# A change to a kernel

A Trainium2 kernel in raw Bass. Each change is traced through the code before it is run; then its result is given, and at the end why.

## The inputs

From the reference program:

~~~python
D_MODEL = 1024
BATCH = 1
SEQ = 256
DEPTH = 1
CHUNK = 64
PLE_DIM = 256
HEAD_DIM = 64
SWA_HEADS = 8
SWA_KV_HEADS = 2
SWA_GROUP = SWA_HEADS // SWA_KV_HEADS
WINDOW = 128
SWA_BLOCK = WINDOW
FOX_HEADS = 8
FOX_BLOCK = 128
D_FF = 4 * D_MODEL
N_BRANCH = 2
RMS_EPS = 1e-6
SWA_Q = SWA_HEADS * HEAD_DIM
SWA_KV = SWA_KV_HEADS * HEAD_DIM
FOX_W = FOX_HEADS * HEAD_DIM
GATE_W = N_BRANCH * D_MODEL
SPLIT_POINTS = tuple(np.cumsum([SWA_Q, SWA_KV, SWA_KV, FOX_W, FOX_W, FOX_W, FOX_HEADS]).tolist())
D_IN = SPLIT_POINTS[-1] + GATE_W
N_HEADS_A = 8
HEAD_DIM_A = 64
ROT_DIM = HEAD_DIM_A // 4
ROPE_THETA = 500000.0
N_HEADS_IDX = 8
HEAD_DIM_IDX = 64
TOPK_MAX = 256
Q_BLOCK = 128
N_HEADS_R = 4
HEAD_DIM_RK = 128
HEAD_DIM_RV = 256
RET_CHUNK = 128
RET_THETA = 10000.0
D_FF_2 = 2816
NORM_EPS = 1e-6
NEG = -1e30
D_IN_2 = sum(SPLIT_SIZES)
_drawn_inputs = setup_inputs
def setup_inputs(seed=0):
    out = dict(first_inputs(seed))
    for name, value in second_inputs(seed + 1).items():
        if name != "x":
            out[name + "_2"] = value
    return out
def setup_inputs(seed=0):
    import zlib
    import numpy as np
    out = dict(_drawn_inputs(seed))
    spreads = {}
    factors = {'g_mix': 6.805,
     'swa_sinks': 8.0,
     'g_mlp': 3.138,
     'g_ple': 132.809,
     'g_final': 2.716,
     'b_ada_2': 4.975,
     'norm1_w_2': 8.0,
     'gn_w_2': 8.0,
     'norm2_w_2': 8.0,
     'final_norm_w_2': 24.104}
    for name, (base, spread) in spreads.items():
        noise = np.random.default_rng([zlib.crc32(name.encode()), seed]).standard_normal(out[name].shape)
        drawn = base * np.exp(spread * noise) if base else spread * noise
        out[name] = __import__('jax').numpy.asarray(drawn.astype(out[name].dtype))
    for name, factor in factors.items():
        out[name] = (out[name] * factor).astype(out[name].dtype)
    return out
~~~

## The kernel

This version passes the check below. Parts that the changes do not touch are left out, as marked.

~~~python
from contextlib import ExitStack
import numpy as np
import concourse.bass as bass
from concourse import mybir
P = 128
F32 = mybir.dt.float32
F32R = mybir.dt.float32r
BF16 = mybir.dt.bfloat16
ALU = mybir.AluOpType
ACT = mybir.ActivationFunctionType
AX = mybir.AxisListType
SEQ = 256
TILES = SEQ // P
D = 1024
KT = D // P
HD = 64
# ... lines 17 to 23 stand in the diff
D_FF_2 = 2816
R_HEADS = 4
# ... lines 26 to 28 left out
KEYS = P + SEQ
TILE_KEYS = [(0, P), (P, KEYS)]
RAW = 8
# ... lines 32 to 35 left out
SQUARE = [(half, kp) for k0 in (0, 2) for half in (0, 1) for kp in (k0, k0 + 1)]
V_GMIX, V_GMLP, V_GPLE, V_NORM1, V_NORM2, V_GN, V_BADA, V_C = 0, 8, 16, 24, 32, 40, 48, 96
V_ROWS = 104
C_IDENT = 0
C_SWA = 128
C_CAUSAL = C_SWA + KEYS
C_UPPER = C_CAUSAL + KEYS
# ... lines 43 to 47 left out
C_COLS = C_SLOPE + HEADS // 2
# ... lines 49 to 55 left out
        chunk = a // 64 - k // 64
# ... lines 57 to 60 left out
    for dim, theta, c0, s0 in ((16, 500000.0, C_COS_A, C_SIN_A), (R_DK, 10000.0, C_COS_R, C_SIN_R)):
# ... lines 62 to 76 left out
SIGNALS = {
# ... lines 78 to 82 left out
    "ada_in0": "w_ada piece 0", "ada_in1": "w_ada piece 1", "ada_in2": "w_ada piece 2", "ada_in3": "w_ada piece 3",
    "ada_rows_in": "the modulation's rows, 128 columns a partition", "stored": "parts of the output written",
# ... lines 85 to 91 stand in the diff
    "squares": "ACT: sums of squares", "ms_done": "DVE: mean squares", "rstd_done": "Pool: rstd", "rstd_id": "DVE: diag(rstd), a tile of rows each",
    "half_done": "DVE: rstd / 2", "nr8_done": "DVE: -rstd / 8", "h_done": "DVE: quarters of the residual",
    "hg_done": "DVE: quarters of residual * g_final", "y_ready": "DVE: the blocks' outputs (2, then 4)",
# ... lines 95 to 101 stand in the diff
    "index_done": "PE: index heads' products", "index_relu": "ACT: their relu", "index_sum": "DVE: heads added", "selected": "DVE: mask of the selected keys",
    "kq_done": "PE: keys by queries", "decayed": "DVE: times the decay", "av_done": "PE: heads' outputs", "gvar": "DVE: variance + eps",
# ... lines 104 to 108 left out
    "pp0_done": "ACT: bank 0 of p's projection copied", "pg_exp": "ACT: tanh of the embedding's gate",
    "c_tanh": "ACT: tanh(c / 2)", "silu_now": "DVE: this tile's silu(c)", "ada_used": "DVE: pieces of w_ada summed",
# ... lines 111 to 117 stand in the diff
    def __init__(self):
        self.slot, self.landed, self.loads = [], [], []
        self.count = [0] * RAW
    def add(self, loads, slot=None):
# ... lines 122 to 133 left out
def build(nc, x, p, g_mix, w_in, b_forget, swa_sinks, w_br_swa, w_br_fox, w_mix_out, g_mlp, w_ff1, w_ff2,
# ... lines 135 to 142 left out
    st = Stream()
    CH1 = [[(0, 0, 512)], [(0, 512, 256), (256, 1792, 256)], [(0, 768, 512)], [(0, 1280, 512)], [(0, 2048, 264)]]\
        + [[(0, 2312 + 512 * i, 512)] for i in range(4)]
    for parts in CH1:
        for kp in range(4):
# ... lines 148 to 150 left out
        for half in range(2):
# ... lines 152 to 154 left out
    for half, kp in SQUARE:
        st.add([(0, 512, pair(w_mix_out[0], kp, 512 * half, 512))])
    U_FF = len(st.slot)
    for kp in range(4):
# ... lines 159 to 162 left out
        for kp in range(4):
# ... lines 164 to 173 left out
    for half in range(2):
        for kp in range(4):
# ... lines 176 to 179 left out
        for kp in range(4):
            st.add([(0, n, pair(w_in_2, kp, c, n))])
    U_BR2 = len(st.slot)
    for half in range(2):
        for kp in range(2):
            st.add([(0, 512, pair(w_attn_proj_2, kp, 512 * half, 512))])
    U_RP = len(st.slot)
    for half in range(2):
        for kp in range(4):
            st.add([(0, 512, pair(w_ret_proj_2, kp, 512 * half, 512))])
    U_WO = len(st.slot)
    for half, kp in SQUARE:
        st.add([(0, 512, pair(w_out_2, kp, 512 * half, 512))])
    U_FN = len(st.slot)
# ... lines 194 to 212 left out
    with ExitStack() as ctx:
        def sb(name, shape, dt=F32):
            return ctx.enter_context(nc.sbuf_tensor(name, shape, dt))
        sems = {name: ctx.enter_context(nc.semaphore(name)) for name in SIGNALS}
        def sem(name):
            return sems[name]
        raw = sb("raw", [P, RAW, 2, 512])
        w_hi = sb("w_hi", [P, SPLIT, 2, 512], F32R)
        w_lo = sb("w_lo", [P, SPLIT, 2, 512], F32R)
        xT = sb("xT", [P, KT, 2, SEQ], F32R)
# ... lines 223 to 226 left out
        nat = sb("nat", [P, 2, TILES, 512])
        junk = sb("junk", [P, 512], BF16)
        cst = sb("cst", [P, C_COLS])
        rstd_id = sb("rstd_id", [P, TILES, P])
# ... lines 231 to 238 stand in the diff
        small = sb("small", [P, 768])
        gate_b = sb("gate_b", [P, 2, D])
        Z = sb("Z", [P, 16768])
        ones = ones_r[:, :].bitcast(F32)
        ident = cst[:, C_IDENT:C_IDENT + P]
        causal = cst[:, C_CAUSAL:C_CAUSAL + KEYS]
        distance = cst[:, C_SWA:C_SWA + KEYS]
        upper = cst[:, C_UPPER:C_UPPER + P]
        at = [0]
        def sm(n):
            at[0] += n
            assert at[0] <= 768
            return small[:, at[0] - n:at[0]]
        rstd = sm(14).rearrange("p (k t) -> p k t", t=2)
# ... lines 253 to 259 stand in the diff
        half_rstd = sm(4).rearrange("p (k t) -> p k t", t=2)
        sink = sm(8)
        nsink = sm(8)
# ... lines 263 to 265 left out
        rden = sm(48).rearrange("p (n t) -> p n t", t=2)
# ... lines 267 to 273 stand in the diff
        ada_col = sm(32)
# ... lines 275 to 277 left out
        gate_a2 = sm(8)
# ... lines 279 to 283 left out
        def z(c0, *dims):
            n = int(np.prod(dims))
            assert c0 + n <= Z.shape[1]
            v = Z[:, c0:c0 + n]
            if len(dims) == 2:
                v = v.rearrange("p (a b) -> p a b", a=dims[0])
            if len(dims) == 3:
                v = v.rearrange("p (a b c) -> p a b c", a=dims[0], b=dims[1])
            assert len(dims) <= 3
            return v
# ... lines 294 to 298 left out
        qbT = z(4224, 4, SEQ)
# ... lines 300 to 305 stand in the diff
        pg = z(8 * D, TILES, D)
# ... lines 307 to 323 left out
        temp = z(15232, 3, 512)
        temp2 = z(5888, 3, 512)
        grow2 = z(10752, D)
        ffn_gate = z(0, 2, 2 * 256)
        ffn_hid = z(1024, 2, 2 * 256)
# ... lines 329 to 331 left out
        B = ctx.enter_context(nc.psum_tensor("B", [P, 8, 512], F32))
        landed = [ctx.enter_context(nc.semaphore(f"landed{i}")) for i in range(RAW)]
        hi_done, lo_done, units_used = sem("hi_done"), sem("lo_done"), sem("units_used")
# ... lines 335 to 338 left out
        def _(sp):
# ... lines 340 to 373 left out
            with sp.Fori(0, (FN_CHUNKS - 1) // 2) as i:
                for q in range(12):
# ... lines 376 to 378 left out
                    if e < 4:
                        for d, w in ((0, w_ffn_gate_2), (256, w_ffn_up_2)):
                            src = w.rearrange("(k p) n -> p k n", p=P)[:, 2 * e:2 * e + 2, bass.ds(i * 512 + 256 * j0, 256)]
                            sp.dma_start(raw[:, st.slot[u], :, d:d + 256], src).then_inc(landed[st.slot[u]], 16)
                    else:
                        src = w_ffn_down_2.rearrange("(k p) (h n) -> p k h n", p=P, n=512)[
                            :, bass.ds(i * 4 + (2 * (j0 - 1) + e - 4), 1), :, :].rearrange("p k h n -> p (k h) n")
# ... lines 386 to 396 stand in the diff
            def root(k, n=1, t0=0, t1=TILES):
                roots[0] += 1
                pool.wait_ge(sem("ms_done"), roots[0])
                nc.gpsimd.tensor_tensor(rstd[:, k:k + n, t0:t1], ms[:, k:k + n, t0:t1], neg_half[:, :, t0:t1][:, 0:n], ALU.pow)\
                    .then_inc(sem("rstd_done"), 1)
# ... lines 402 to 408 left out
            pool.dma_start(sink, swa_sinks.partition_broadcast(P).rearrange("p a n -> p (a n)")).then_inc(sem("sinks_in"), 16)
            pool.dma_start(bf, b_forget.partition_broadcast(P).rearrange("p a n -> p (a n)")).then_inc(sem("forget_in"), 16)
            pool.wait_ge(sem("neg_half"), 1)
# ... lines 412 to 417 stand in the diff
            wa = w_ada_2.rearrange("(k p) n -> p k n", p=P)
# ... lines 419 to 427 left out
            for i, v in enumerate((2, 5)):
                part = ada_acc[0:1, v * D:(v + 1) * D]
# ... lines 430 to 440 left out
                        .then_inc(sem("gate_b_in"), 16)
            pool.wait_ge(sem("y_ready"), TILES)
            pool.wait_ge(sem("ada_rows_in"), 32)
            pool.wait_ge(sem("gate_b_in"), 256)
# ... lines 445 to 453 left out
            pool.dma_start(grow2, final_norm_w_2[None, :].partition_broadcast(P).rearrange("p a n -> p (a n)")).then_inc(sem("grow2_in"), 16)
# ... lines 455 to 457 left out
        @block.scalar
# ... lines 459 to 465 stand in the diff
            def split_to(u_last):
                for u in range(done[0], u_last + 1):
                    split_hi(u, spans(u), st.landed[u], u - SPLIT + 1 if u >= SPLIT else None)
                done[0] = max(done[0], u_last + 1)
# ... lines 470 to 485 left out
            squared_so_far = [0]
            def squares(k, half, ready, count, src=None, tiles=range(TILES)):
# ... lines 488 to 492 left out
                        act.wait_ge(sem("squares"), squared_so_far[0])
                    nc.scalar.activation(junk[:, :], src[:, t, 512 * half:512 * half + 512], ACT.Square, scale=D ** -0.5,
                                         accum_out=sq[:, k, half, t:t + 1]).then_inc(sem("squares"), 1)
# ... lines 496 to 568 left out
            for n in range(2 * HEADS + 4):
# ... lines 570 to 579 left out
                if n == 0:
                    act.wait_ge(sem("f_logit"), 1)
                    nc.scalar.activation(fa, fz, ACT.Abs).then_inc(sem("f_act"), 1)
                    act.wait_ge(sem("f_act"), 1)
                    nc.scalar.activation(fa, fa, ACT.Exp, scale=-1.0).then_inc(sem("f_act"), 1)
                    act.wait_ge(sem("f_act"), 2)
# ... lines 586 to 592 stand in the diff
                    head_exp(n, n < HEADS)
# ... lines 594 to 606 left out
                squares(1, half, sem("h_done"), 2 * half + 1)
# ... lines 608 to 671 left out
                    squares(3, half, sem("h_done"), 9 + 2 * half, tiles=(t,))
# ... lines 673 to 676 left out
                squares(2, half, sem("h_done"), 2 * half + 5)
# ... lines 678 to 697 left out
            def modulate(bank, kt0, a, b, buf, pairs=(0, 1)):
                if 0 in pairs:
                    act.wait_ge(sem("wt_done"), wt[0] + 1)
                    wt[0] += 1
                    modulated[0] += 1
                    if modulated[0] > 3:
                        act.wait_ge(sem("affine_lo"), 2 * (modulated[0] - 3))
                v = buf[:, (modulated[0] - 1) % 3, :]
                for pair in pairs:
                    for kk in (2 * pair, 2 * pair + 1):
                        k = kt0 + kk
                        m = nc.scalar.activation(v[:, kk * P:(kk + 1) * P], B[:, bank, kk * P:(kk + 1) * P], ACT.Identity,
                                                 scale=a[:, k:k + 1], bias=b[:, k:k + 1])
                    m.then_inc(sem("affine"), 1)
# ... lines 712 to 719 left out
            for q in range(60):
# ... lines 721 to 765 left out
                if q >= 47 and (q - 47) % 3 == 0 and (q - 47) // 3 < R_HEADS:
# ... lines 767 to 770 left out
                    for t in range(TILES):
                        last = nc.scalar.activation(nat[:, i % 2, t, 0:R_DV], B[:, 6 + i % 2, t * R_DV:(t + 1) * R_DV], ACT.Identity,
                                                    scale=grstd[:, i, t:t + 1], bias=gshift[:, i, t:t + 1])
# ... lines 774 to 781 left out
            for half in range(2):
                squares(5, half, sem("h_done"), 13 + half, tiles=(0,))
# ... lines 784 to 794 stand in the diff
            def ffn_hi(par, count):
                act.wait_ge(sem("ffn_hid"), count)
                nc.scalar.activation(sT_hi[:, 2 * par:2 * par + 2, :], ffn_hid[:, par, :].rearrange("p (k n) -> p k n", k=2),
                                     ACT.Copy).then_inc(sem("ffn_hi"), 1)
            def ffn_minor(par, count, used):
# ... lines 800 to 804 left out
                        .then_inc(sem("ffn_minor"), 1)
            def ffn_tanh(par, sums):
                act.wait_ge(sem("ffn_sums"), sums)
                nc.scalar.activation(ffn_act[:, par, :], ffn_gate[:, par, :], ACT.Tanh, scale=0.5).then_inc(sem("ffn_tanh"), 1)
# ... lines 809 to 812 left out
            def ffn_two_chunks(i, last):
# ... lines 814 to 817 left out
                        act.wait_ge(sem("down_gated"), i * 4 + {4: 1, 5: 2, 10: 3, 11: 4, 12: 5, 13: 6}[q])
# ... lines 819 to 822 left out
                for half in range(2):
# ... lines 824 to 829 left out
                    ffn_hi(1 - half, i * 2 + (half + 2))
# ... lines 831 to 847 stand in the diff
            chain = [0]
            def link(ins):
                chain[0] += 1
                ins.then_inc(sem("dve_chain"), 1)
                dve.wait_ge(sem("dve_chain"), chain[0])
            def split_to(u_last):
                for u in range(done[0], u_last + 1):
                    dve.wait_ge(hi_done, u + 1)
                    n = spans(u)
                    nc.vector.tensor_tensor(w_lo[:, u % SPLIT, :, 0:n], raw[:, st.slot[u], :, 0:n],
                                            w_hi[:, u % SPLIT, :, 0:n].bitcast(F32), ALU.subtract).then_inc(lo_done, 1)
                done[0] = max(done[0], u_last + 1)
# ... lines 860 to 874 left out
            def mean_square_of(k, t, count):
                dve.wait_ge(sem("squares"), count)
                nc.vector.scalar_tensor_tensor(ms[:, k, t:t + 1], sq[:, k, 0, t:t + 1], EPS, sq[:, k, 1, t:t + 1], ALU.add,
                                               ALU.add).then_inc(sem("ms_done"), 1)
            def mean_square(k, count):
                dve.wait_ge(sem("squares"), count)
# ... lines 881 to 904 left out
            def head_min(n, table, slope=1.0, floor=BIG):
                dve.wait_ge(sem("scores_done"), n + 1)
                if n >= 2:
                    dve.wait_ge(sem("pt_done"), n - 1)
                for t, (k0, k1) in enumerate(TILE_KEYS):
                    last = nc.vector.tensor_tensor_reduce(prob[:, n % 2, k0:k1], B[:, 4 + n % 2, k0:k1], table[:, k0:k1], slope, floor,
                                                          ALU.add, ALU.min, rmin[:, n, t:t + 1])
                last.then_inc(sem("rmin_done"), 1)
# ... lines 913 to 920 left out
            def head_out_lo(m, kt):
# ... lines 922 to 932 stand in the diff
                dve.wait_ge(upper_half, 1)
                nc.vector.tensor_tensor(w_lo[:, 0, kk, :], raw[:, 0, kk, :], w_hi[:, 0, kk, :].bitcast(F32),
                                        ALU.subtract).then_inc(lower_half, 1)
                if kk == 0:
                    for k, (x_upper, x_lower) in enumerate(((sem("x_hi"), sem("x_lo")), (sem("wt_hi"), sem("wt_lo")))):
# ... lines 938 to 952 left out
            mean_square(0, 4).then_inc(sem("ms_done"), 1)
            dve.wait_ge(sem("rstd_done"), 1)
            nc.vector.tensor_scalar(half_rstd[:, 0, :], rstd[:, 0, :], 0.5, None, ALU.mult).then_inc(sem("half_done"), 1)
# ... lines 956 to 975 stand in the diff
                    copy_T_halves(1, ka_pad, (4,), 2, 1)
# ... lines 977 to 984 left out
            last.then_inc(sem("f_logit"), 1)
# ... lines 986 to 1007 stand in the diff
                    nc.vector.scalar_tensor_tensor(v, v, 1.0, B[:, bank + t, :], ALU.add, ALU.mult).then_inc(sem("gated"), 1)
            def merge(half, count):
                for t in range(TILES):
                    dve.wait_ge(sem("gated"), count + t + 1)
# ... lines 1012 to 1015 left out
                nc.vector.scalar_tensor_tensor(v, B[:, bank, :], factor, v, ALU.mult, ALU.add).then_inc(sem("h_done"), 1)
# ... lines 1017 to 1055 left out
            mean_square(1, 8).then_inc(sem("ms_done"), 1)
# ... lines 1057 to 1096 left out
            dve.wait_ge(sem("rstd_done"), 2)
# ... lines 1098 to 1112 left out
                    nc.vector.scalar_tensor_tensor(hv, v, 0.5, hv, ALU.mult, ALU.add).then_inc(sem("h_done"), 1)
                    dve.wait_ge(sem("h_done"), 9 + 2 * half + t)
# ... lines 1115 to 1117 left out
            mean_square(2, 12).then_inc(sem("ms_done"), 1)
            split_to(U_PG + 4)
            dve.wait_ge(sem("rstd_done"), 3)
# ... lines 1121 to 1129 left out
                dve.wait_ge(sem("squares"), 17 + 3 * t)
# ... lines 1131 to 1133 left out
                nc.vector.scalar_tensor_tensor(ms[:, 4, one], ms[:, 3, one], EPS, ms[:, 4, one], ALU.mult, ALU.add).then_inc(sem("ms_done"), 1)
            def scaled_identity(k, roots, tiles=range(TILES)):
                dve.wait_ge(sem("rstd_done"), roots)
# ... lines 1137 to 1150 left out
                                            ALU.subtract).then_inc(sem("affine_lo"), 1)
# ... lines 1152 to 1174 left out
                nc.vector.tensor_scalar(h[:, t, :], pg[:, t, :], rstd[:, 3, t:t + 1], None, ALU.mult).then_inc(sem("y_ready"), 1)
# ... lines 1176 to 1286 left out
            def merge2(half, count):
                for t in range(TILES):
# ... lines 1289 to 1312 stand in the diff
            gate_branch2(1, 1, 6)
# ... lines 1314 to 1339 stand in the diff
            split_to(U_FN + 3)
            split_modulated(1, 4, temp2, (1,))
            def ffn_lo(par, count):
                dve.wait_ge(sem("ffn_hi"), count)
                nc.vector.tensor_tensor(sT_lo[:, 2 * par:2 * par + 2, :], ffn_hid[:, par, :].rearrange("p (k n) -> p k n", k=2),
                                        sT_hi[:, 2 * par:2 * par + 2, :].bitcast(F32), ALU.subtract).then_inc(sem("ffn_lo"), 1)
# ... lines 1346 to 1348 left out
                    dve.wait_ge(sem("ffn_minor"), minor + i)
                    nc.vector.tensor_tensor(v, B[:, 2 * i:2 * i + 2, 0:SEQ], v, ALU.add).then_inc(sem("ffn_sums"), 1)
                dve.wait_ge(sem("ffn_tanh"), count)
                a = ffn_act[:, par, :]
                nc.vector.scalar_tensor_tensor(a, a, 1.0, ffn_gate[:, par, :], ALU.add, ALU.mult).then_inc(sem("ffn_silu"), 1)
                dve.wait_ge(sem("ffn_silu"), count)
                nc.vector.tensor_tensor(ffn_hid[:, par, :], ffn_hid[:, par, :], a, ALU.mult).then_inc(sem("ffn_hid"), 1)
# ... lines 1356 to 1368 left out
                    nc.vector.tensor_tensor(v, v, gate_b[:, 1, :].rearrange("p (h n) -> p h n", h=2), ALU.mult).then_inc(sem("down_gated"), 1)
# ... lines 1370 to 1383 left out
            def add_out(t, half, bank, c0=0, n=512):
                v = h[:, t, 512 * half + c0:512 * half + c0 + n]
                nc.vector.tensor_tensor(v, B[:, bank, 0:n], v, ALU.add).then_inc(sem("h_done"), 1)
            def weight_out(i, t, half):
                dve.wait_ge(sem("h_done"), 18 + i)
                nc.vector.tensor_tensor(temp[:, i, :], h[:, t, 512 * half:512 * half + 512], grow2[:, 512 * half:512 * half + 512],
                                        ALU.mult).then_inc(sem("out_weighted"), 1)
            dve.wait_ge(units_used, U_FNE)
            add_out(1, 1, 7)
            dve.wait_ge(sem("grow2_in"), 16)
            for half in range(2):
# ... lines 1395 to 1422 stand in the diff
                nc.tensor.matmul(bank, xh, wh, start=start, stop=False)
# ... lines 1424 to 1434 left out
            def unit_T(u, xh, xl, kt0, banks, first, last):
                s = u % SPLIT
                for i in range(4):
                    bank, c0 = banks[i // 2], SEQ * (i % 2)
                    cols = slice(i * P, (i + 1) * P)
# ... lines 1440 to 1447 left out
            def unit_T2(u, x2, kt0, first, last, sums=None, free=None):
                s = u % SPLIT
                for i in range(4):
                    if free is not None and i % 2 == 0:
                        pe.wait_ge(sem(sums), free + i // 2)
                    cols = slice(i * P, (i + 1) * P)
# ... lines 1454 to 1469 left out
            def unit_T2_first(u, x2, kt0, first):
                s = u % SPLIT
                for i in range(4):
                    cols = slice(i * P, (i + 1) * P)
# ... lines 1474 to 1482 stand in the diff
                                         x2[:, kt0 + kk, :, P:2 * P], start=False, stop=False)
                        m = nc.tensor.matmul(B[:, i, SEQ:2 * SEQ], w_lo[:, s, kk, cols], x2[:, kt0 + kk, 0, :], start=False,
# ... lines 1485 to 1491 stand in the diff
                    rows = slice(t * P, (t + 1) * P)
# ... lines 1493 to 1529 left out
            def pair_scores(n, qT, keys, opens, name):
                for t, (k0, k1) in enumerate(TILE_KEYS):
                    for odd in range(2):
                        rows = slice(odd * HD, (odd + 1) * HD)
                        m = nc.tensor.matmul(B[:, 4 + odd, k0:k1], qT[rows, t * P:(t + 1) * P], keys[odd][rows, 0:k1 - k0],
                                             start=opens, stop=opens or t == 1)
                m.then_inc(sem(name), 2)
# ... lines 1537 to 1539 left out
            pe.wait_ge(sem("ones"), 1)
# ... lines 1541 to 1595 left out
            for n in range(2 * HEADS + 4):
# ... lines 1597 to 1604 left out
                else:
# ... lines 1606 to 1611 left out
                    pe.wait_ge(lo_done, u + 1)
                    unit_pair(u, sT_hi, sT_lo, 2 * (i % 2), ((2, 3), (0, 1))[i // 2], i % 2 == 0, i % 2 == 1)
# ... lines 1614 to 1647 stand in the diff
            for i in range(4):
                u = U_BR + 4 + i
                pe.wait_ge(lo_done, u + 1)
# ... lines 1651 to 1670 left out
                    pe.wait_ge(sem("h_done"), 2)
# ... lines 1672 to 1678 left out
                    pe.wait_ge(sem("h_done"), 4)
# ... lines 1680 to 1704 left out
                pe.wait_ge(sem("h_done"), 6 + 2 * r)
# ... lines 1706 to 1747 left out
                pe.wait_ge(sem("affine_lo"), kp + 1)
# ... lines 1749 to 1751 left out
                pe.wait_ge(sem("affine_lo"), 4 + kp + 1)
                unit_rows(U_IN2 + kp, xT_hi, xT_lo, 2 * kp, 1, 1, kp == 0, kp == 3).then_inc(units_used, 1)
            NAT_T = {10: (4, (6, 7), 2), 11: (5, (6,), 1), 15: (6, (6, 7), 2), 19: (7, (6, 7), 2), 27: (8, (6, 7), 2), 31: (9, (6, 7), 2)}
# ... lines 1755 to 1845 left out
                        pe.wait_ge(sem("h_done"), 14)
# ... lines 1847 to 1857 left out
            for kp in range(4):
                if kp == 3:
                    pe.wait_ge(sem("h_done"), 16)
                    pe.wait_ge(sem("rstd_id"), 4)
                    normed_rows(h, 1, (5, 7))
# ... lines 1863 to 1872 stand in the diff
                        u = U_FNL + 6 * half + e
                        if e == 4:
                            pe.wait_ge(sem("ffn_lo"), i * 2 + (half + 1))
                        pe.wait_ge(lo_done, i * 12 + (u + 1))
# ... lines 1877 to 1885 left out
            pe.wait_ge(sem("ffn_lo"), FN_CHUNKS)
            pe.wait_ge(lo_done, U_FNE + 2)
            for t in range(TILES):
                rows = slice(t * P, (t + 1) * P)
                for half in range(2):
                    own = t == 1 and half == 1
                    for piece in range(2 if own else 1):
                        n = SEQ if own else 2 * SEQ
                        cols = slice(SEQ * piece, SEQ * piece + n)
# ... lines 1895 to 1898 left out
                        m.then_inc(sem("ffn_out"), 1)
# ... lines 1900 to 1912 left out
    tables, decay = constants()
# ... lines 1914 to 1918 left out
~~~

## The check

Each version is built for the chip and then run in the instruction-level simulator with its race detector on. The run must end, and the outputs must be finite and agree with the reference within bounds. A version can fail by a data race, a semaphore race, a deadlock, NaN or inf, wrong values, a read of memory that it has not written, or a refusal by the build. The simulator fills memory that was never written with NaN and refuses most reads of bytes that still belong to an earlier tile.

## Change 1, to the kernel above

~~~diff
--- before.py
+++ after.py
@@ -17,7 +17,6 @@
 HEADS = 8
 EPS = 1e-6
 BIG = 1e30
-LO_ROW = 64
 TAKEN = -3e38
 FAR = float(2.0 ** 100)
 D_FF = 4096
@@ -85,7 +84,7 @@
     "hi_done": "ACT: units' upper halves", "lo_done": "DVE: units' lower halves, the raw slot is free",
     "units_used": "PE: units' products done, the split slot is free", "last_first_tile": "PE: first tile of rows of a stage's last unit",
     "vec_T": "PE: vectors as columns", "vec_done": "ACT: their copies", "ones": "DVE: ones", "zeros": "DVE: zeros under the one-row table",
-    "lf_zero": "DVE: zeros under the forget logs", "tables": "DVE: float32r tables", "nsink": "DVE: minus the sinks",
+    "nsink": "DVE: minus the sinks",
     "neg_half": "Pool: exponent -1/2", "pads_zero": "Pool: zeros beside the heads' keys and values", "dve_chain": "DVE: results that its next instruction reads",
     "wt_done": "PE: banks transposed", "wt_hi": "ACT: their upper halves", "wt_lo": "DVE: their lower halves, the bank is free",
     "affine": "DVE: modulated contraction tiles", "affine_lo": "DVE: lower halves of modulated pairs",
@@ -95,7 +94,7 @@
     "evac": "ACT: chunks out of their banks", "roped": "DVE: chunks rotated", "natT_bank": "PE: banks of transposed q, k",
     "natT_copied": "DVE: chunks of transposed q, k copied",
     "f_logit": "DVE: logits", "f_act": "ACT: steps of ln(1 + exp(-|f|))", "log_f": "DVE: log of the gates",
-    "cum_done": "PE: cumulative sums", "cum_hi": "ACT: their upper halves", "cum_lo": "DVE: their lower halves",
+    "cum_done": "PE: cumulative sums", "cum_out": "ACT: their copy", "cum_stored": "their copy in DRAM", "bias_in": "cumulative sums on all partitions", "bias_table": "Pool: heads' tables, cumulative sums and causal mask",
     "scores_done": "PE: minus scores", "rmin_done": "DVE: row minima", "exp_done": "ACT: exponentials", "probs_done": "DVE: probabilities",
     "pt_done": "PE: probabilities transposed", "pt_copied": "ACT: their copy", "pv_done": "PE: heads' outputs",
     "aT_hi": "ACT: pairs of heads, upper halves", "aT_lo": "DVE: pairs of heads, lower halves",
@@ -111,7 +110,7 @@
     "gate_bias_added": "Pool: gates' bias", "gate_b_in": "gates on all partitions", "gate_sum": "PE: half the gates, summed over the partitions", "gate_rows_out": "ACT: their copy",
     "ada_rows": "PE: shifts and scales summed over the partitions", "ada_rows_out": "ACT: their copy", "ada_cols": "PE: as columns",
     "mod_1": "DVE: columns of the first norm", "mod_2": "DVE: columns of the second norm",
-    "ffn_minor": "ACT: copies of the minor products of a chunk's gate and up part", "ffn_sums": "DVE: a chunk's gate (odd counts) and up part (even) out of their banks", "ffn_tanh": "ACT: tanh(gate / 2)", "ffn_silu": "DVE: twice silu", "ffn_hid": "DVE: twice the hidden units",     "ffn_hi": "ACT: upper halves", "ffn_lo": "DVE: lower halves", "ffn_out": "PE: the output's banks", "down_gated": "DVE: units of w_ffn_down times the gate's columns", "y_scaled": "ACT: a part of the output scaled",
+    "ffn_minor": "ACT: copies of the minor products of a chunk's gate and up part", "ffn_sums": "DVE: a chunk's gate (odd counts) and up part (even) out of their banks", "ffn_tanh": "ACT: tanh(gate / 2)", "ffn_silu": "DVE: twice silu", "ffn_hid": "DVE: twice the hidden units",     "ffn_hi": "ACT: upper halves", "ffn_lo": "DVE: lower halves", "ffn_out": "PE: the output's banks", "out_gated": "DVE: units of w_out times the gate's columns", "down_gated": "DVE: units of w_ffn_down times the gate's columns", "y_scaled": "ACT: parts of the output scaled",
     "out_weighted": "DVE: a part of the residual times final_norm_w_2",
 }
 class Stream:
@@ -231,8 +230,8 @@
         selected = sb("selected", [P, KEYS])
         one_row = sb("one_row", [P, 64])
         halves = sb("halves", [P, 32])
-        pick = sb("pick", [LO_ROW + HEADS, HEADS, P], F32R)
-        cum = sb("cum", [LO_ROW + HEADS, KEYS], F32R)
+        cum = sb("cum", [HEADS, KEYS])
+        cum_dram = nc.dram_tensor("forget_sums", (HEADS, KEYS), F32, kind="Internal").ap()
         ones_r = sb("ones_r", [P, P], F32R)
         vrows = sb("vrows", [P, P])
         vec = sb("vec", [P, V_ROWS])
@@ -253,7 +252,6 @@
         ms = sm(14).rearrange("p (k t) -> p k t", t=2)
         sq = sm(28).rearrange("p (k i t) -> p k i t", i=2, t=2)
         sq_end = sm(1)
-        ms_part = sm(1)
         nr8 = sm(2)
         rstd2 = sm(2)
         neg_half = sm(8).rearrange("p (k t) -> p k t", t=2)
@@ -267,7 +265,7 @@
         esink = sm(16).rearrange("p (n t) -> p n t", t=2)
         fz = sm(16).rearrange("p (t n) -> p t n", t=2)
         fa = sm(16).rearrange("p (t n) -> p t n", t=2)
-        lf = sm(2 * (LO_ROW + HEADS)).rearrange("p (t n) -> p t n", t=2)
+        lf = sm(2 * HEADS).rearrange("p (t n) -> p t n", t=2)
         silu_c = sm(8)
         silu_now = sm(1)
         ctmp = sm(8)
@@ -300,6 +298,7 @@
         kb_pad = z(5248, 4, 2, SEQ)
         vb_pad = z(7296, TILES, 17 * HD)
         gates = z(9472, TILES, 2, D)
+        forget = z(13568, HEADS, KEYS)
         ada_acc = z(0, 6 * D)
         ada_raw = z(6 * D, 4, 1536)
         p_sb = z(6 * D + 6144, TILES, SEQ)
@@ -386,11 +385,11 @@
                         sp.dma_start(raw[:, st.slot[u], :, :], src).then_inc(landed[st.slot[u]], 16)
             for u in range(U_FNE, U_END):
                 load(u)
-            for t, half, ready, count in ((0, 0, "y_ready", TILES + 1), (0, 1, "y_ready", TILES + 2), (1, 0, "y_scaled", 1), (1, 1, "y_ready", TILES + 3)):
-                    sp.wait_ge(sem(ready), count)
-                    sp.dma_start(out[0, t * P:(t + 1) * P, 512 * half:512 * half + 512],
-                                 h[:, t, 512 * half:512 * half + 512]).then_inc(sem("stored"), 16)
-            sp.wait_ge(sem("stored"), 64)
+            for t, c0, n, ready, count in ((0, 0, 512, "y_scaled", 1), (0, 512, 512, "y_scaled", 2), (1, 0, SEQ, "y_scaled", 3),
+                                           (1, 512, SEQ, "y_ready", TILES + 1), (1, SEQ, SEQ, "y_scaled", 4), (1, 512 + SEQ, SEQ, "y_ready", TILES + 2)):
+                sp.wait_ge(sem(ready), count)
+                sp.dma_start(out[0, t * P:(t + 1) * P, c0:c0 + n], h[:, t, c0:c0 + n]).then_inc(sem("stored"), 16)
+            sp.wait_ge(sem("stored"), 96)
         @block.gpsimd
         def _(pool):
             roots = [0]
@@ -412,6 +411,10 @@
             root(0)
             for i, v in enumerate((2, 5)):
                 pool.dma_start(gate_b[0:1, i, :], b_ada_2[None, v * D:(v + 1) * D]).then_inc(sem("gate_bias_in"), 16)
+            pool.wait_ge(sem("cum_out"), 1)
+            pool.dma_start(cum_dram, cum[:, :]).then_inc(sem("cum_stored"), 16)
+            pool.wait_ge(sem("cum_stored"), 16)
+            pool.dma_start(forget.rearrange("p h n -> p (h n)"), cum_dram[None, :, :].partition_broadcast(P).rearrange("p a h n -> p (a h n)"))                .then_inc(sem("bias_in"), 16)
             pool.wait_ge(sem("mixed_done"), 4)
             pool.dma_start(p_sb, p[0, 0].rearrange("(t p) n -> p t n", p=P)).then_inc(sem("p_in"), 16)
             pool.dma_start(g_row, g_final[None, :].partition_broadcast(P).rearrange("p a n -> p (a n)")).then_inc(sem("g_row_in"), 16)
@@ -459,7 +462,10 @@
         def _(act):
             done = [0]
             def split_hi(u, n, landed_at, used_at):
-                act.wait_ge(landed[st.slot[u]], landed_at)
+                if U_WO <= u < U_FN:
+                    act.wait_ge(sem("out_gated"), u - U_WO + 1)
+                else:
+                    act.wait_ge(landed[st.slot[u]], landed_at)
                 if used_at is not None:
                     act.wait_ge(units_used, used_at)
                 nc.scalar.activation(w_hi[:, u % SPLIT, :, 0:n], raw[:, st.slot[u], :, 0:n], ACT.Copy).then_inc(hi_done, 1)
@@ -586,7 +592,7 @@
                     nc.scalar.activation(fa, fa, ACT.Ln, bias=1.0).then_inc(sem("f_act"), 1)
                 if n == 1:
                     act.wait_ge(sem("cum_done"), 1)
-                    nc.scalar.activation(cum[:, :], B[0:LO_ROW + HEADS, 7, 0:KEYS], ACT.Copy).then_inc(sem("cum_hi"), 1)
+                    nc.scalar.activation(cum[:, :], B[0:HEADS, 7, 0:KEYS], ACT.Copy).then_inc(sem("cum_out"), 1)
                 if 0 <= n - 2 < 16:
                     head_pt(n - 2)
                 if n < 16:
@@ -784,11 +790,10 @@
             split_to(U_FN + 1)
             squares(5, 0, sem("h_done"), 14, tiles=(1,))
             act.wait_ge(sem("mod_2"), 1)
+            split_to(U_FN + 2)
             modulate(4, 0, gate_a2, ada_col[:, 16:24], temp2)
-            split_to(U_FN + 2)
-            modulate(6, 4, gate_a2, ada_col[:, 16:24], temp2, (0,))
+            modulate(6, 4, gate_a2, ada_col[:, 16:24], temp2)
             squares(5, 1, sem("h_done"), 15, tiles=(1,))
-            modulate(6, 4, gate_a2, ada_col[:, 16:24], temp2, (1,))
             split_to(U_FN + 3)
             modulate(5, 0, gate_a2, ada_col[:, 16:24], temp2)
             modulate(7, 4, gate_a2, ada_col[:, 16:24], temp2)
@@ -831,17 +836,22 @@
             with act.Fori(0, FN_LAST) as i:
                 ffn_two_chunks(i, False)
             ffn_two_chunks(FN_LAST, True)
+            def scale_out(i, t, c0, n, at):
+                nc.scalar.activation(h[:, t, c0:c0 + n], temp[:, i, at:at + n], ACT.Copy, scale=rstd[:, 6, t:t + 1]).then_inc(sem("y_scaled"), 1)
             for t, half in ((0, 0), (0, 1), (1, 0)):
                 squares(6, half, sem("h_done"), 18 + t + half, tiles=(t,))
-            for piece, total in enumerate((sq[:, 6, 1, 1:2], sq_end)):
-                act.wait_ge(sem("h_done"), 21 + piece)
-                act.wait_ge(sem("squares"), squared_so_far[0])
-                nc.scalar.activation(junk[:, 0:SEQ], h[:, 1, 512 + SEQ * piece:512 + SEQ * (piece + 1)], ACT.Square, scale=D ** -0.5,
-                                     accum_out=total).then_inc(sem("squares"), 1)
-                squared_so_far[0] += 1
+            act.wait_ge(sem("out_weighted"), 2)
+            act.wait_ge(sem("rstd_done"), 8)
+            scale_out(0, 0, 0, 512, 0)
+            act.wait_ge(sem("h_done"), 21)
+            act.wait_ge(sem("squares"), squared_so_far[0])
+            nc.scalar.activation(junk[:, 0:SEQ], h[:, 1, 512:512 + SEQ], ACT.Square, scale=D ** -0.5,
+                                 accum_out=sq[:, 6, 1, 1:2]).then_inc(sem("squares"), 1)
+            scale_out(1, 0, 512, 512, 0)
             act.wait_ge(sem("out_weighted"), 3)
             act.wait_ge(sem("rstd_done"), 9)
-            nc.scalar.activation(h[:, 1, 0:512], temp[:, 2, :], ACT.Copy, scale=rstd[:, 6, 1:2]).then_inc(sem("y_scaled"), 1)
+            for piece in range(2):
+                scale_out(2, 1, SEQ * piece, SEQ, SEQ * piece)
         @block.vector
         def _(dve):
             done = [0]
@@ -922,11 +932,15 @@
                 dve.wait_ge(sem("aT_hi"), m + 1)
                 nc.vector.tensor_tensor(sT_lo[:, kt, :], B[:, 7, (m % 2) * SEQ:(m % 2 + 1) * SEQ],
                                         sT_hi[:, kt, :].bitcast(F32), ALU.subtract).then_inc(sem("aT_lo"), 1)
+            def mask_tables(i):
+                dve.wait_ge(sem("bias_in"), 16)
+                diagonal = forget[:, i:i + 2, :].rearrange("p h (a b) -> p h a b", b=P)[:, :, 0:3:2, :]
+                mask = causal[:, None, 0:P].to_broadcast([P, 2, P])
+                nc.vector.tensor_tensor(diagonal, diagonal, mask[:, :, None, :].to_broadcast([P, 2, 2, P]), ALU.add).then_inc(sem("bias_table"), 1)
             nc.vector.memset(one_row[:, :], 0.0).then_inc(sem("zeros"), 1)
             dve.wait_ge(sem("zeros"), 1)
             nc.vector.memset(one_row[:, 31:32], 1.0)
             nc.vector.memset(halves[:, :], 0.5)
-            nc.vector.memset(lf, 0.0).then_inc(sem("lf_zero"), 1)
             nc.vector.memset(ones, 1.0).then_inc(sem("ones"), 1)
             dve.wait_ge(sem("vec_done"), 1)
             for kk, (upper_half, lower_half) in enumerate(((sem("first_hi"), sem("first_lo")), (hi_done, lo_done))):
@@ -956,20 +970,12 @@
             nc.vector.tensor_scalar(nr8, rstd[:, 0, :], -HD ** -0.5, None, ALU.mult).then_inc(sem("nr8_done"), 1)
             split_to(AHEAD + 3)
             dve.wait_ge(sem("ident_in"), 16)
-            def pick_tables(heads):
-                for i in heads:
-                    nc.vector.tensor_copy(pick[0:LO_ROW, i, :], cst[0:LO_ROW, C_IDENT + i:C_IDENT + i + 1].to_broadcast([LO_ROW, P]))
-                    low = C_IDENT + LO_ROW + i
-                    last = nc.vector.tensor_copy(pick[LO_ROW:LO_ROW + HEADS, i, :], cst[LO_ROW:LO_ROW + HEADS, low:low + 1].to_broadcast([HEADS, P]))
-                last.then_inc(sem("tables"), 1)
             dve.wait_ge(sem("sinks_in"), 16)
             nc.vector.tensor_scalar(nsink, sink, -1.0, None, ALU.mult).then_inc(sem("nsink"), 1)
             dve.wait_ge(sem("nsink"), 1)
             dve.wait_ge(sem("consts_in"), 16)
             for k in range(4):
                 split_to(4 * k + 7 + AHEAD)
-                if k < 3:
-                    pick_tables(range(3 * k, min(3 * k + 3, HEADS)))
                 if k == 0:
                     copy_T_scaled(0, qaT, (4, 5), cst[:, C_SLOPE:C_COLS])
                 elif k == 1:
@@ -986,22 +992,19 @@
             for n in range(2 * HEADS + 4):
                 if n == 0:
                     dve.wait_ge(sem("f_act"), 3)
-                    dve.wait_ge(sem("lf_zero"), 1)
-                    for row in (0, LO_ROW):
-                        nc.vector.scalar_tensor_tensor(lf[:, :, row:row + HEADS], fz, 0.0, fa, ALU.min, ALU.subtract).then_inc(sem("log_f"), 1)
-                if n == 2:
-                    dve.wait_ge(sem("cum_hi"), 1)
-                    low = slice(LO_ROW, LO_ROW + HEADS)
-                    nc.vector.tensor_tensor(cum[low, :], B[low, 7, 0:KEYS], cum[low, :].bitcast(F32), ALU.subtract).then_inc(sem("cum_lo"), 1)
+                    nc.vector.scalar_tensor_tensor(lf, fz, 0.0, fa, ALU.min, ALU.subtract).then_inc(sem("log_f"), 1)
                 if n < HEADS:
                     head_min(n, distance, 2.0 ** -(n + 1), nsink[:, n:n + 1])
                 elif n < 16:
-                    head_min(n, causal)
+                    dve.wait_ge(sem("bias_table"), (n - HEADS) // 2 + 1)
+                    head_min(n, forget[:, n - HEADS, :])
                 split_to(20 + n + AHEAD)
                 if n < 16:
                     head_norm(n, n < HEADS)
                 if n >= 4 and n % 2 == 0 and n < 20:
                     head_out_lo(n // 2 - 2, n // 2 - 2)
+                if n >= HEADS - 1 and n % 2 == 1 and n < 2 * HEADS - 1:
+                    mask_tables(n - HEADS + 1)
             def gate_branch(g, half, bank):
                 for t in range(TILES):
                     v = gates[:, t, g, 512 * half:512 * half + 512]
@@ -1289,24 +1292,30 @@
                     dve.wait_ge(sem("gated"), count + t + 1)
                     nc.vector.tensor_tensor(nat[:, half, t, :], gates2[0, half][:, t, :], gates2[1, half][:, t, :], ALU.add)\
                         .then_inc(sem("mixed_done"), 1)
-            def add_gated(t, half, bank, g, i):
-                v = temp[:, i % 2, :]
-                if i >= 2:
-                    dve.wait_ge(sem("h_done"), 12 + 4 * g + i - 1)
-                link(nc.vector.tensor_tensor(v, B[:, bank, :], gate_b[:, g, 512 * half:512 * half + 512], ALU.mult))
-                hv = h[:, t, 512 * half:512 * half + 512]
-                nc.vector.tensor_tensor(hv, v, hv, ALU.add).then_inc(sem("h_done"), 1)
+            def gate_out(units):
+                for i in units:
+                    u, half = U_WO + i, SQUARE[i][0]
+                    dve.wait_ge(landed[st.slot[u]], st.landed[u])
+                    v = raw[:, st.slot[u], :, :]
+                    nc.vector.tensor_tensor(v, v, gate_b[:, 0:1, 512 * half:512 * half + 512].to_broadcast([P, 2, 512]), ALU.mult)\
+                        .then_inc(sem("out_gated"), 1)
+            def add_out(t, half, bank):
+                v = h[:, t, 512 * half:512 * half + 512]
+                nc.vector.tensor_tensor(v, B[:, bank, :], v, ALU.add).then_inc(sem("h_done"), 1)
             split_to(U_RP + 2)
+            dve.wait_ge(sem("gate_b_in"), 256)
             dve.wait_ge(sem("evac"), 24)
             dve.wait_ge(units_used, U_BR2 + 4)
             gate_branch2(0, 0, 2)
             gate_branch2(0, 1, 0)
             split_to(U_RP + 2 + AHEAD)
+            gate_out((0, 1))
             dve.wait_ge(units_used, U_RP + 4)
             gate_branch2(1, 0, 4)
             split_to(U_RP + 6)
             merge2(0, 12)
             split_to(U_WO)
+            gate_out((2, 3, 4))
             wide_lo((2, 3), sT_hi, sT_lo, 0)
             split_to(U_WO + 1)
             dve.wait_ge(units_used, U_WO)
@@ -1314,26 +1323,28 @@
             split_to(U_WO + 2)
             merge2(1, 14)
             split_to(U_WO + 1 + AHEAD)
+            gate_out((5,))
             wide_lo((0, 1), sT_hi, sT_lo, 4)
+            gate_out((6,))
+            split_to(U_WO + 5)
+            gate_out((7,))
             split_to(U_WO + 7)
-            dve.wait_ge(sem("gate_b_in"), 256)
             for half in range(2):
                 dve.wait_ge(sem("last_first_tile"), 3 + half)
-                add_gated(0, half, 4 + 2 * half, 0, half)
+                add_out(0, half, 4 + 2 * half)
             mean_square_of(5, 0, 22)
             scaled_identity(5, 6, (0,))
             dve.wait_ge(units_used, U_WO + 6)
-            add_gated(1, 0, 5, 0, 2)
-            split_to(U_FN)
+            add_out(1, 0, 5)
+            split_to(U_FN + 1)
             split_modulated(0, 0, temp2)
             dve.wait_ge(units_used, U_WO + 8)
-            add_gated(1, 1, 7, 0, 3)
+            add_out(1, 1, 7)
             split_modulated(0, 4, temp2, (0,))
             mean_square_of(5, 1, 24)
             split_modulated(0, 4, temp2, (1,))
             scaled_identity(5, 7, (1,))
             split_modulated(1, 0, temp2, (0,))
-            split_to(U_FN + 1)
             split_modulated(1, 0, temp2, (1,))
             split_to(U_FN + 2)
             split_modulated(1, 4, temp2, (0,))
@@ -1395,28 +1406,23 @@
                 dve.wait_ge(sem("ffn_out"), half + 1)
                 add_out(0, half, 4 + 2 * half)
                 weight_out(half, 0, half)
+            mean_square_of(6, 0, 26)
             dve.wait_ge(sem("ffn_out"), 3)
             add_out(1, 0, 5)
-            mean_square_of(6, 0, 26)
+            weight_out(2, 1, 0)
             for piece in range(2):
                 dve.wait_ge(sem("ffn_out"), 4 + piece)
-                if piece == 0:
-                    dve.wait_ge(sem("h_done"), 17)
                 add_out(1, 1, piece, SEQ * piece, SEQ)
-            dve.wait_ge(sem("out_weighted"), 2)
-            dve.wait_ge(sem("rstd_done"), 8)
-            for half in range(2):
-                nc.vector.tensor_scalar(h[:, 0, 512 * half:512 * half + 512], temp[:, half, :], rstd[:, 6, 0:1], None, ALU.mult)\
+            dve.wait_ge(sem("h_done"), 22)
+            last_piece = h[:, 1, 512 + SEQ:D]
+            link(nc.vector.tensor_tensor_reduce(temp[:, 0, SEQ:2 * SEQ], last_piece, last_piece, 1.0 / D, EPS, ALU.mult, ALU.add, sq_end))
+            dve.wait_ge(sem("squares"), 28)
+            nc.vector.scalar_tensor_tensor(ms[:, 6, 1:2], sq[:, 6, 0, 1:2], sq_end, sq[:, 6, 1, 1:2], ALU.add, ALU.add).then_inc(sem("ms_done"), 1)
+            dve.wait_ge(sem("rstd_done"), 9)
+            for piece in range(2):
+                cols = slice(512 + SEQ * piece, 512 + SEQ * (piece + 1))
+                nc.vector.scalar_tensor_tensor(h[:, 1, cols], h[:, 1, cols], rstd[:, 6, 1:2], grow2[:, cols], ALU.mult, ALU.mult)\
                     .then_inc(sem("y_ready"), 1)
-            dve.wait_ge(sem("squares"), 28)
-            link(nc.vector.scalar_tensor_tensor(ms_part, sq[:, 6, 0, 1:2], EPS, sq[:, 6, 1, 1:2], ALU.add, ALU.add))
-            dve.wait_ge(sem("squares"), 29)
-            nc.vector.tensor_tensor(ms[:, 6, 1:2], ms_part, sq_end, ALU.add).then_inc(sem("ms_done"), 1)
-            weight_out(2, 1, 0)
-            dve.wait_ge(sem("h_done"), 22)
-            dve.wait_ge(sem("rstd_done"), 9)
-            hv = h[:, 1, 512:D]
-            nc.vector.scalar_tensor_tensor(hv, hv, rstd[:, 6, 1:2], grow2[:, 512:D], ALU.mult, ALU.mult).then_inc(sem("y_ready"), 1)
         @block.tensor
         def _(pe):
             def mm3(bank, xh, xl, wh, wl, start, stop):
@@ -1474,9 +1480,9 @@
                     for kk in range(2):
                         nc.tensor.matmul(B[:, i, :].rearrange("p (e n) -> p e n", e=2)[:, :, 0:P], w_hi[:, s, kk, cols],
                                          x2[:, kt0 + kk, :, 0:P], start=first and kk == 0, stop=False)
-            def unit_T2_second(u, x2, kt0, last):
+            def unit_T2_second(u, x2, kt0, last, tiles=range(4)):
                 s = u % SPLIT
-                for i in range(4):
+                for i in tiles:
                     cols = slice(i * P, (i + 1) * P)
                     for kk in range(2):
                         nc.tensor.matmul(B[:, i, :].rearrange("p (e n) -> p e n", e=2)[:, :, P:2 * P], w_hi[:, s, kk, cols],
@@ -1485,7 +1491,8 @@
                                              stop=last and kk == 1)
                     if last and i == 1:
                         m.then_inc(sem("first_bank"), 1)
-                m.then_inc(units_used, 1)
+                if 3 in tiles:
+                    m.then_inc(units_used, 1)
             def last_unit(u, xh, xl, kt0, banks):
                 s = u % SPLIT
                 for t in range(TILES):
@@ -1614,34 +1621,29 @@
                 if n < 16 and n % 2 == 0:
                     if n == 0:
                         pe.wait_ge(sem("natT_copied"), 4)
-                    if n == HEADS:
-                        pe.wait_ge(sem("tables"), 3)
-                        pe.wait_ge(sem("cum_lo"), 1)
                     if n >= 2:
                         pe.wait_ge(sem("rmin_done"), n)
                     swa, pair_ = n < HEADS, (n % HEADS) // 2
                     if swa:
                         pair_scores(n, qaT[:, pair_, :], [ka_pad[:, n // 4, odd, :] for odd in range(2)], True, "scores_done")
                     else:
-                        for odd in range(2):
-                            nc.tensor.matmul(B[:, 4 + odd, 0:KEYS], pick[:, n - HEADS + odd, :], cum[:, :], start=True, stop=False)
-                        pair_scores(n, qbT[:, pair_, :], [kb_pad[:, pair_, odd, :] for odd in range(2)], False, "scores_done")
+                        pair_scores(n, qbT[:, pair_, :], [kb_pad[:, pair_, odd, :] for odd in range(2)], True, "scores_done")
                 if n >= 4 and n % 2 == 0:
                     k = n - 4
                     if k == 0:
-                        pe.wait_ge(sem("cum_lo"), 1)
+                        pe.wait_ge(sem("cum_out"), 1)
                     if k < HEADS:
                         pair_pv(k, va_pad, (k // 4, k // 4))
                     else:
                         pair_pv(k, vb_pad, (k - HEADS, k - HEADS + 1))
                 if n == 1:
-                    pe.wait_ge(sem("log_f"), 2)
+                    pe.wait_ge(sem("log_f"), 1)
                     pe.wait_ge(sem("consts_in"), 16)
                     pe.wait_ge(sem("ones"), 1)
                     for c0 in (0, P):
-                        nc.tensor.matmul(B[0:LO_ROW + HEADS, 7, c0:c0 + P], lf[:, 0, :], upper, start=True, stop=True)
-                    nc.tensor.matmul(B[0:LO_ROW + HEADS, 7, SEQ:KEYS], lf[:, 0, :], ones, start=True, stop=False)
-                    nc.tensor.matmul(B[0:LO_ROW + HEADS, 7, SEQ:KEYS], lf[:, 1, :], upper, start=False, stop=True).then_inc(sem("cum_done"), 1)
+                        nc.tensor.matmul(B[0:HEADS, 7, c0:c0 + P], lf[:, 0, :], upper, start=True, stop=True)
+                    nc.tensor.matmul(B[0:HEADS, 7, SEQ:KEYS], lf[:, 0, :], ones, start=True, stop=False)
+                    nc.tensor.matmul(B[0:HEADS, 7, SEQ:KEYS], lf[:, 1, :], upper, start=False, stop=True).then_inc(sem("cum_done"), 1)
                 if 0 <= n - 2 < 16:
                     head_pt(n - 2)
             pe.wait_ge(sem("aT_lo"), 8)
@@ -1863,10 +1865,15 @@
                 pe.wait_ge(sem("affine_lo"), 8 + kp + 1)
                 pe.wait_ge(hi_done, U_FN + kp + 1)
                 unit_T2_first(U_FN + kp, xT, 2 * kp, kp == 0)
-            for kp in range(4):
+            for kp in range(2):
                 pe.wait_ge(sem("affine_lo"), 12 + kp + 1)
                 pe.wait_ge(lo_done, U_FN + kp + 1)
-                unit_T2_second(U_FN + kp, xT, 2 * kp, kp == 3)
+                unit_T2_second(U_FN + kp, xT, 2 * kp, False)
+            for tiles in ((0, 1), (2, 3)):
+                for kp in (2, 3):
+                    pe.wait_ge(sem("affine_lo"), 12 + kp + 1)
+                    pe.wait_ge(lo_done, U_FN + kp + 1)
+                    unit_T2_second(U_FN + kp, xT, 2 * kp, kp == 3, tiles)
             def two_chunks(i, opens, last=False):
                 for half in range(2):
                     for e in range(6):
~~~

### Trace

**Step 1. Hunks in order.**
- Constants and signals: LO_ROW goes. `lf_zero`, `tables`, `cum_hi` and `cum_lo` go. `cum_out`, `cum_stored`, `bias_in`, `bias_table` and `out_gated` come.
- Buffers: `pick` and `ms_part` go; `cum` becomes [8, 384] F32; DRAM `forget_sums` is new; `lf` shrinks to 16 columns; `forget` is new at Z 13568.
- SP: six output stores, `stored` to 96.
- Pool: `cum` to DRAM, then broadcast into `forget`.
- ACT: units of w_out wait on `out_gated`; `cum` copy; modulate order; tail `scale_out`.
- DVE: `mask_tables`, single `lf` write, `head_min` with `forget`, `gate_out`, `add_out`, earlier splits, tail.
- PE: scores without `pick`, M=8 cumulative sums, `unit_T2_second` by tiles.

**Step 2. Forget table, bounds and values.** `forget = z(13568, HEADS, KEYS)` covers 13568 to 16640, inside 16768. `gates` ends at 9472 + 4096 = 13568, so the two are disjoint. `temp` (15232 on) overlaps `forget`; its printed uses are in the second block. Other Z users stand in left-out lines. `pick` formerly put cum[i, k] on every query row; the broadcast puts the same row on every partition. The slice 0:3:2 of three 128-column blocks picks blocks 0 and 2, the diagonal blocks of TILE_KEYS (0,128) and (128,384). The AP has three free dims (2, 2, 128), and the mask has steps 0, 0, 1. The contents of `causal` are left out; its diagonal blocks being equal and its middle zero is the natural reading.

**Step 3. Forget table, order.** ACT increments `cum_out` after the copy; Pool waits 1, stores, waits `cum_stored` 16, then loads. That is the completion wait the Trainium skill's DMA page asks for between dependent DMAs. `mask_tables` runs at n=7 (i=0), 9, 11 and 13 (i=6), making `bias_table` 1 to 4. `head_min` waits (n-8)//2+1: n=8 needs 1, n=10 needs 2, n=14 needs 4. All are already issued on DVE. Could Pool block anyone? Its next wait was already `mixed_done` 4, later than n=1. Closed.

**Step 4. Cumulative sums on PE.** `lf[:, 0, :]` is [128, 8], out is B[0:8, 7]. `log_f` counts 1 now and PE waits 1. Three groups start in bank 7 one after another, and only the last accumulates, so the cleared bits harm nothing. PE waits `cum_out` before the first pv reuses bank 7; DVE no longer reads the sums there.

**Step 5. Gated units of w_out.** `gate_out` multiplies raw by gate columns of the unit's own half, SQUARE[i][0]. The product x(W·gate) equals the former gated product. Unit U_WO+4 needs its raw slot freed by unit U_WO-4 if slots go round in eights, and `split_to(U_WO)` has released it. `split_to(U_WO + 1 + AHEAD)` follows gates 0 to 4, so it needs AHEAD at most 3; the value is left out. The moved `gate_b_in` wait depends on Pool; Pool itself waits 256 directly after `y_ready` TILES, which DVE gives long before. ACT's split positions there are left out.

**Step 6. ACT and DVE around U_FN.** `unit_T2_first` takes four units before any release, so SPLIT is at least 4, and `split_to(U_FN + 2)` needs at most units_used U_WO+7, which PE reaches without the modulated tiles. `squares(5, 1)` after the whole `modulate(6, 4)` needs h_done 16, given before DVE's wait on squares 24. No cycle appears.

**Step 7. `unit_T2_second`.** For kp 2, 3 tiles (0, 1) run first, with `first_bank` at kp=3, i=1; then tiles (2, 3) give units_used twice. The total stays four, only the order between the banks changes, and the skill's TensorE page has matmuls completing in program order, so `first_bank` still covers banks 0 and 1.

**Step 8. Tail counts.** `add_out(1, 1, 7)` makes h_done 17; tile 0 gives 18 and 19; tile 1 half 0 gives 20; the pieces 21 and 22. The removed wait on 17 is covered by `weight_out(2, 1, 0)`, which waits 20. ACT squares are 25, 26, 27, then 28 for the first piece. The second piece is reduced on DVE: sum/D plus EPS into `sq_end`, one EPS in all. The stores' counts match: y_scaled 1 to 4, y_ready TILES+1 and +2, six times 16 = 96.

**Step 9. Tail, scratch in `temp`.** The new reduction writes its elementwise result somewhere:
`link(nc.vector.tensor_tensor_reduce(temp[:, 0, SEQ:2 * SEQ], last_piece, last_piece, ...))`.
That is temp slot 0, columns 256 to 511. Who still reads slot 0? `weight_out(0, 0, 0)` filled its 512 columns, and ACT's `scale_out(0, 0, 0, 512, 0)` reads `temp[:, 0, 0:512]`, columns 256 to 511 included. Is the read before the write?

ACT's read comes after `out_weighted` 2 and `rstd_done` 8, that is after DVE's `mean_square_of(6, 0, 26)` and Pool's root. DVE after that mean square waits on: ffn_out 3, h_done 20, ffn_out 4 and 5, h_done 22. h_done is DVE's own; ffn_out is PE's, and PE's printed final loop waits on ffn_lo and lo_done, nothing of `y_scaled` (its lines 1895 to 1898 are left out). The wait that would cover the read, `squares` 28, whose increment is issued on ACT after `scale_out(0)`, stands after the reduction on DVE. `link` waits only `dve_chain`, after the write.

So nothing printed orders ACT's read of columns 256 to 511 with DVE's write. If Pool or ACT is late, row tile 0's output columns 256 to 511 would carry squares instead.

**Step 10. Remaining tail access.** The final DVE product writes h[:, 1, 512:1024] after squares 28 (ACT's read of the first piece) and its own reduction. `scale_out(2)` writes h[:, 1, 0:512] after out_weighted 3. Both are ordered.

**Step 11. Weighing.** The unseen AHEAD and ACT split positions leave a small chance of a deadlock earlier, and the left-out Z users a small one of another overlap. The missing order on temp slot 0 rests on printed lines and holds on every schedule for a detector that follows semaphores. The forecast is a data race between ACT's `scale_out(0, ...)` read and DVE's reduction write.

Verdict before the run: it fails with a data race (chance of passing: 8 in 100).

### Result

The version failed with a data race.

~~~text
RaceCondition: Single-core race (core 0)
WRITE(Z) without proper synchronization with prior op READ(Z) which is Activation instruction #667, but this WRITE is only synchronized with Activation instructions through #665.
Prior Instruction I-1994 : ACT Activation wait:S[rstd_done]>=8 out=[dt.float32@h_set:[[2048, 128], [1, 512]]] in=[dt.float32@Z_set+15232:[[16768, 128], [1, 512]], 0, dt.float32@small_set+12:[[768, 128], [1, 1]], 0] func=ActivationFunctionType.Copy  update:S[y_scaled]++1
Current Instruction I-3451 : DVE TENSOR_TENSOR_REDUCE wait:S[h_done]>=22 out=[dt.float32@Z_set+15488:[[16768, 128], [1, 256]], dt.float32@small_set+56:[[768, 128], [1, 1]]] in=[dt.float32@h_set+1792:[[2048, 128], [1, 256]], dt.float32@h_set+1792:[[2048, 128], [1, 256]], 0.000001, 0.0009765625] isa_opcode=174 verify=True op_name=TENSOR_TENSOR_REDUCE rd1_en=True subdim=0 shape=CustomDveShape.TTSS imm2=0.0 row=2 perf_max=0 stateful=False 
~~~

## Trying a fix

Step 9 found this. Prior READ #667, I-1994, is `scale_out(0, 0, 0, 512, 0)` on Z 15232 to 15743; I-3451 writes 15488 to 15743 after only `h_done` 22, synchronized through #665. A wait for `y_scaled` 1, that read's own increment, supplies the order.

~~~diff
--- before.py
+++ after.py
@@ -1416,4 +1416,5 @@
             dve.wait_ge(sem("h_done"), 22)
             last_piece = h[:, 1, 512 + SEQ:D]
+            dve.wait_ge(sem("y_scaled"), 1)
             link(nc.vector.tensor_tensor_reduce(temp[:, 0, SEQ:2 * SEQ], last_piece, last_piece, 1.0 / D, EPS, ALU.mult, ALU.add, sq_end))
             dve.wait_ge(sem("squares"), 28)
~~~

The first `y_scaled` increment comes from the racing read itself, so DVE now writes after it. Later increments come from ACT after the counted one. ACT reaches it with `out_weighted` 2 and `rstd_done` 8, both fed by DVE instructions issued before the new wait, so no cycle forms. The closing accesses and counts are ordered as steps 8 and 10 hold. The remaining risk is wrong values, which the race stopped the check from comparing. Chance of passing: 91 in 100.

The patched version passed the check.

The run confirms that the order closes the race and that the outputs agree in the simulator; the patched version was not run on a chip. The patch cures the fault and gives up the overlap of the reduction with ACT's `scale_out(0, ...)`. Moving the `squares` 28 wait ahead of the reduction would also cover the read, with more order. The cause's "after only `h_done` 22" is false: `ffn_out` waits and `squares` 26, in `mean_square_of(6, 0, 26)`, come earlier.

## Why change 1 failed

The rule comes from the message: no write before a semaphore covers another engine's read of the same bytes. Before the change DVE itself read `temp[:, half, :]` to scale row tile 0, and ACT squared both last pieces into `junk`, so no scratch write met another engine's read in slot 0. The Trainium skill's overview page calls unsynchronised concurrent access a real hazard: a late ACT on a chip could send squares to the output (not run).

The trace in hindsight. Step 9 decided it, naming both instructions, the columns and the late wait. Step 5 is false in one place: "Pool itself waits 256 directly after `y_ready` TILES"; between them stands `pool.wait_ge(sem("ada_rows_in"), 32)`. Steps 2, 5 and 6 rested on left-out lines: other users of Z, AHEAD and ACT's split positions. The patched version keeps those lines and settles them for the simulator: no deadlock from the gated units and no other overlap reported.

To carry over. When an added instruction needs a throwaway output, treat that output as a write: list the pending reads and writes of the chosen bytes, its own engine's included, and check that a wait or an explicit drain covering them stands before the write, not after it.
